# A change to a kernel

A Trainium2 kernel in raw Bass. Each change is traced through the code before it is run; then its result is given, and at the end why.

## The inputs

From the reference program:

~~~python
D_MODEL = 1024
BATCH = 1
SEQ = 1024
DEPTH = 2
DEC_BATCH = 1
DEC_SEQ = 1024
PAST_LEN = 128
N_MIXERS = 2
HEAD_DIM = 64
N_HEADS_A = 16
DILATIONS = ((128, 1), (512, 4), (2048, 16))
N_DIL = len(DILATIONS)
DIL_BLOCK_Q = 64
N_BUCKETS = 32
T5_MAX_DISTANCE = 1024
N_HEADS_B = 16
GRID_W = 64
NA_KH = 8
NA_KW = 16
NA_COL_BLOCK = 16
NA_KEY_COLS = NA_COL_BLOCK + NA_KW
N_GROUPS = 4
EXPERTS_PER_GROUP = 8
N_EXPERTS = N_GROUPS * EXPERTS_PER_GROUP
TOP_K = 2
D_EXPERT = 512
ALPHA = (2 * DEPTH) ** 0.25
BETA = (8 * DEPTH) ** -0.25
N_A_LAYERS = (DEPTH + 1) // 2
N_B_LAYERS = DEPTH // 2
LN_EPS = 1e-5
NEG_INF = -1e30
kernel_name = "hybrid_dilated_neighbourhood_hmoe_encoder"
_drawn_inputs = setup_inputs
def setup_inputs(seed: int = 0) -> dict:
    key = jax.random.key(seed)
    ks = jax.random.split(key, 17)
    f32 = jnp.float32
    def nrm(k, shape, scale):
        return jax.random.normal(k, shape, f32) * scale
    da = N_HEADS_A * HEAD_DIM
    db = N_HEADS_B * HEAD_DIM
    return {
        "x_prompt": nrm(ks[0], (BATCH, SEQ, D_MODEL), 1.0),
        "x_sample": nrm(ks[1], (DEC_BATCH, DEC_SEQ, D_MODEL), 1.0),
        "t5_table": nrm(ks[2], (N_BUCKETS, N_HEADS_A), 0.5),
        "w_qkv_a": nrm(ks[3], (N_A_LAYERS, D_MODEL, N_DIL * 3 * da), D_MODEL ** -0.5),
        "w_o_a": nrm(ks[4], (N_A_LAYERS, da, D_MODEL), BETA * da ** -0.5),
        "w_qkv_b": nrm(ks[5], (N_B_LAYERS, D_MODEL, 3 * db), D_MODEL ** -0.5),
        "w_o_b": nrm(ks[6], (N_B_LAYERS, db, D_MODEL), BETA * db ** -0.5),
        "rpb_b": nrm(ks[7], (N_B_LAYERS, N_HEADS_B, 2 * NA_KH - 1, 2 * NA_KW - 1), 0.5),
        "ln_g": 1.0 + nrm(ks[8], (DEPTH, 2, D_MODEL), 0.02),
        "ln_b": nrm(ks[9], (DEPTH, 2, D_MODEL), 0.02),
        "w_rg": nrm(ks[10], (DEPTH, D_MODEL, N_GROUPS), D_MODEL ** -0.5),
        "b_rg": nrm(ks[11], (DEPTH, N_GROUPS), 0.01),
        "w_re": nrm(ks[12], (DEPTH, D_MODEL, N_EXPERTS), D_MODEL ** -0.5),
        "b_re": nrm(ks[13], (DEPTH, N_EXPERTS), 0.01),
        "w1": nrm(ks[14], (DEPTH, N_EXPERTS, D_MODEL, D_EXPERT), D_MODEL ** -0.5),
        "w3": nrm(ks[15], (DEPTH, N_EXPERTS, D_MODEL, D_EXPERT), D_MODEL ** -0.5),
        "w2": nrm(ks[16], (DEPTH, N_EXPERTS, D_EXPERT, D_MODEL), BETA * D_EXPERT ** -0.5),
    }
def setup_inputs(seed=0):
    import zlib
    import numpy as np
    out = dict(_drawn_inputs(seed))
    spreads = {}
    factors = {'t5_table': 2.685, 'b_rg': 7.175, 'b_re': 6.652}
    for name, (base, spread) in spreads.items():
        noise = np.random.default_rng([zlib.crc32(name.encode()), seed]).standard_normal(out[name].shape)
        drawn = base * np.exp(spread * noise) if base else spread * noise
        out[name] = __import__('jax').numpy.asarray(drawn.astype(out[name].dtype))
    for name, factor in factors.items():
        out[name] = (out[name] * factor).astype(out[name].dtype)
    return out
~~~

## The kernel

This version passes the check below. Parts that the changes do not touch are left out, as marked.

~~~python
from contextlib import ExitStack, contextmanager
import math
import numpy as np
import concourse.bass as bass
from concourse import mybir
F32 = mybir.dt.float32
F32R = mybir.dt.float32r
BF16 = mybir.dt.bfloat16
I32 = mybir.dt.int32
U32 = mybir.dt.uint32
ALU = mybir.AluOpType
ACT = mybir.ActivationFunctionType
AX = mybir.AxisListType
P = 128
D = 1024
# ... lines 16 to 18 left out
TOKENS = N_SEQ * SEQ
TILES = TOKENS // P
SEQ_TILES = SEQ // P
HALF = 512
HEADS = 16
# ... lines 24 to 32 left out
GRID_H = SEQ // GRID_W
NA_KH = 8
NA_KW = 16
N_GROUPS = 4
PER_GROUP = 8
N_EXPERTS = N_GROUPS * PER_GROUP
TOP_K = 2
# ... lines 40 to 46 left out
BLOCKS = (TOKENS * TOP_K - N_EXPERTS) // P + N_EXPERTS
SLOTS = (BLOCKS + 1) * P
MAX_BLOCKS_OF_ONE = TOKENS // P
EXPERT_PIECES = 12
W13_PIECES = 8
W2_PIECES = 4
# ... lines 53 to 90 left out
def grid_tiles():
    out = []
    for i in range(GRID_H // 2):
        lo = min(max(2 * i - NA_KH // 2, 0), GRID_H - NA_KH)
# ... lines 95 to 112 left out
class Scratch:
    def __init__(self, nc):
        def dram(name, shape):
            return nc.dram_tensor(name, shape, F32, kind="Internal").ap()
        self.bias_rows = dram("bias_rows", (HEADS, N_ROW))
        self.bias_a = dram("bias_a", (HEADS, P, B_COLS))
        self.rpb_rows = dram("rpb_rows", (HEADS * (2 * NA_KH - 1), 2 * GRID_W - 1))
        self.rpb_raw = dram("rpb_raw", (HEADS, P, NA_TN * GRID_W))
        self.bias_b = dram("bias_b", (HEADS, P, (NA_TN + IN_TN) * GRID_W))
        self.qT = dram("qT", (N_SEQ * N_DIL, HEADS, 2, HD, SEQ))
        self.kT = dram("kT", (N_SEQ * N_DIL, HEADS, 2, HD, SEQ))
        self.v = dram("v", (N_SEQ * N_DIL, SEQ, D))
        self.o = dram("o", (N_DIL, PAIRS, TOKENS, OROW))
        self.x1 = dram("x1", (TOKENS, D))
        self.x2 = dram("x2", (TOKENS, D))
        self.ys = dram("ys", (SLOTS, D))
# ... lines 129 to 131 left out
    def sem(name):
        taken.append(nc.alloc_semaphore(f"{tag}_{name}"))
        return taken[-1]
# ... lines 135 to 139 left out
def project_qkv(nc, tag, x, w, ident, classes, qT, kT, v, clear=(), bias=None):
    with ExitStack() as ctx:
        def sb(name, shape, dt=F32):
            return ctx.enter_context(nc.sbuf_tensor(f"{tag}_{name}", shape, dt))
        sem = ctx.enter_context(phase_semaphores(nc, tag))
        n_g = len(classes)
        PASSES = SEQ // HALF
        KH = KC // 2
        COLS = HALF // 2
        PRODUCTS = 7
        W_RING, RAW_RING, BANKS, ROWS = 3, 5, 6, 5
# ... lines 151 to 166 left out
        w_hi = sb("w_hi", [P, W_RING, KH, COLS], F32R)
        w_lo = sb("w_lo", [P, W_RING, KH, COLS], F32R)
# ... lines 169 to 173 left out
        x_loaded = [sem(f"x_loaded{i}") for i in range(ROWS)]
# ... lines 175 to 233 left out
        with nc.Block() as block:
# ... lines 235 to 434 left out
            def _(act):
# ... lines 436 to 465 left out
                def finish(p):
# ... lines 467 to 471 left out
                    for u in range(2):
# ... lines 473 to 477 left out
                        low = low_units(n) + 2 * (m - 3) + u
# ... lines 479 to 632 left out
class BiasWork:
    def __init__(self, scratch, rpb, c_edge, c_inner):
        self.scratch, self.rpb, self.c_edge, self.c_inner = scratch, rpb, c_edge, c_inner
def bias_rows(nc, t5_table, c_bucket, stored_rows):
    with ExitStack() as ctx:
        sem = ctx.enter_context(phase_semaphores(nc, "br"))
# ... lines 639 to 664 left out
def dilated_attention(nc, ident, scratch):
# ... lines 666 to 682 left out
    with ExitStack() as ctx:
        def sb(name, shape, dt=F32):
            return ctx.enter_context(nc.sbuf_tensor(f"da_{name}", shape, dt))
        sem = ctx.enter_context(phase_semaphores(nc, "da"))
# ... lines 687 to 708 left out
        summed = sem("summed")
# ... lines 710 to 910 left out
def first(t):
    return isinstance(t, int) and t == 0
def row_broadcast(row):
    return bass.AP(row.tensor, row.offset, [[0, P], [1, row.shape[-1]]])
def merge_and_norm(nc, tag, n_g, x, w_o, gain, shift, w_rg, b_rg, w_re, b_re, ident, logits, scratch):
# ... lines 916 to 921 left out
    with ExitStack() as ctx:
        def sb(name, shape, dt=F32):
            return ctx.enter_context(nc.sbuf_tensor(f"{tag}_{name}", shape, dt))
        def ps(name, shape):
            return ctx.enter_context(nc.psum_tensor(f"{tag}_{name}", shape, F32))
        sem = ctx.enter_context(phase_semaphores(nc, tag))
# ... lines 928 to 932 left out
        gain_sb = sb("gain", [P, D])
        shift_sb = sb("shift", [P, D])
        o_in = sb("o_in", [P, 2, n_g, PAIRS * OROW])
        x_in = sb("x_in", [P, 2, D])
        low = sb("low", [P, HEADS])
        gap, part, mass, weight = (sb(n, [P, n_g, HEADS]) for n in ("gap", "part", "mass", "weight"))
        total = sb("total", [P, HEADS])
# ... lines 940 to 950 left out
        x1 = sb("x1", [P, 2, D])
# ... lines 952 to 959 left out
        x_loaded = [sem(f"x_loaded{i}") for i in range(2)]
# ... lines 961 to 980 left out
        with nc.Block() as block:
# ... lines 982 to 1131 left out
            def _(dve):
# ... lines 1133 to 1137 left out
                def weigh_first(t):
# ... lines 1139 to 1151 left out
                    dve.tensor_tensor(by_branch(gap[:]), by_pair(low[:]).unsqueeze(1).to_broadcast([P, n_g, PAIRS, 2]),
                                      stat(u, 0), ALU.subtract).then_inc(gapped, 1)
                def weigh_rest(t):
# ... lines 1155 to 1158 left out
                    dve.tensor_tensor(by_branch(mass[:]), by_branch(part[:]), stat(u, 1), ALU.mult).then_inc(massed, 1)
# ... lines 1160 to 1163 left out
                    dve.reciprocal(inverse[:], total[:]).then_inc(inverted, 1)
                    dve.wait_ge(inverted, t + 1)
                    dve.tensor_tensor(weight[:], part[:], inverse[:].unsqueeze(1).to_broadcast([P, n_g, HEADS]),
                                      ALU.mult).then_inc(weighted, 1)
# ... lines 1168 to 1182 left out
                def lo(t):
# ... lines 1184 to 1188 left out
                def add_residual(t):
                    dve.wait_ge(x_loaded[t % 2], 16 * (t // 2 + 1))
# ... lines 1191 to 1197 left out
                def measure(t):
                    u = t % 2
                    for h in range(2):
                        dve.wait_ge(added, 2 * t + h + 1)
                        dve.bn_stats(stats[:, h, :], res[:, bass.ts(h, HALF)]).then_inc(halves, 1)
                    dve.wait_ge(halves, 2 * t + 2)
                    dve.sem_inc(stepped, 1)
# ... lines 1205 to 1208 left out
                def centre(t):
                    u = t % 2
                    dve.wait_ge(guessed, t + 1)
                    dve.scalar_tensor_tensor(out=check[:], in0=mean_var[:, u, 1:2], scalar=guess[:, u],
                                             in1=guess[:, u], op0=ALU.mult, op1=ALU.mult).then_inc(checked, 1)
# ... lines 1214 to 1217 left out
                    dve.scalar_tensor_tensor(out=centred[:], in0=res[:], scalar=mean_var[:, u, 0:1], in1=gain_sb[:],
                                             op0=ALU.subtract, op1=ALU.mult).then_inc(gained, 1)
                def finish(t):
                    u = t % 2
                    dve.wait_ge(checked, t + 1)
                    dve.tensor_scalar(fix[:], check[:], -0.5, 1.5, ALU.mult, ALU.add).then_inc(fixed, 1)
                    dve.wait_ge(fixed, t + 1)
                    dve.tensor_tensor(rstd[:], guess[:, u], fix[:], ALU.mult).then_inc(rooted, 1)
# ... lines 1226 to 1230 left out
                    dve.scalar_tensor_tensor(out=x1[:, u], in0=centred[:], scalar=rstd[:], in1=shift_sb[:],
                                             op0=ALU.mult, op1=ALU.add).then_inc(x1_done, 1)
# ... lines 1233 to 1270 left out
class Routing:
    def __init__(self, ctx, nc, tag):
        def sb(name, shape, dt=F32):
            return ctx.enter_context(nc.sbuf_tensor(f"{tag}_{name}", shape, dt))
        self.logits = sb("logits", [P, TILES, N_GROUPS + N_EXPERTS])
        self.gates = sb("gates", [P, TILES, TOP_K])
        self.slots = sb("slots", [P, TILES, TOP_K], U32)
        self.tokens = sb("tokens", [P, BLOCKS + 2], U32)
# ... lines 1279 to 1288 stand in the diff
        self.w2_loaded = [sem(f"w2_loaded{i}") for i in range(W2_PIECES // 2)]
    def load_w13(self, eng, e, side, i):
        w = (self.w1, self.w3)[i // 2][bass.ds(e, 1), (i % 2) * HALF:(i % 2 + 1) * HALF, :]
        at = side * W13_PIECES + 2 * i
        dst = self.w13_raw[:, at:at + 2, :] if isinstance(at, int) else self.w13_raw[:, bass.ds(at, 2), :]
        return eng.dma_start(dst.rearrange("p a (k f) -> p (a k) f", k=2),
                             w.rearrange("a (k p) f -> p (a k) f", p=P))
    def split_first(self, act, pieces):
        for p in pieces:
            if p % 2 == 0:
                act.wait_ge(self.w13_loaded[p // 2], 32)
            act.activation(self.w_hi[:, p, :], self.w13_raw[:, p, :], ACT.Copy)
    def load_w2(self, eng, e, i):
        src = self.w2[bass.ds(e, 1), 2 * i * P:2 * (i + 1) * P, :].rearrange("a (k p) n -> p (a k) n", p=P)
        return eng.dma_start(self.w2_raw[:, 2 * i:2 * i + 2, :], src)
def route_tokens(nc, tag, routing, weights, const, scratch):
    with ExitStack() as ctx:
        def sb(name, shape, dt=F32):
            return ctx.enter_context(nc.sbuf_tensor(f"{tag}_{name}", shape, dt))
        sem = ctx.enter_context(phase_semaphores(nc, tag))
        T, G, N, E, B = TILES, N_GROUPS, PER_GROUP, N_EXPERTS, BLOCKS + 1
# ... lines 1310 to 1320 left out
        in_group, rank, one1, one2, either, base_in, picked = (sb(n, [P, T, N]) for n in (
# ... lines 1322 to 1327 left out
        n_rows, ends, starts, passed = (sb(n, [P, E]) for n in ("n_rows", "ends", "starts", "passed"))
        passed_by = sb("passed_by", [P, 2])
        expert_side = sb("expert_side", [1, 2, B])
        expert, side = expert_side[:, 0], expert_side[:, 1]
        change, used, new, count, fetch, ahead, after, pack = (sb(n, [1, B]) for n in (
            "change", "used", "new", "count", "fetch", "ahead", "after", "pack"))
        term = sb("term", [1, B - 1])
        total = sb("total", [1, 1])
# ... lines 1336 to 1342 left out
        bounded, expert_turned, expert_copied = sem("bounded"), sem("expert_turned"), sem("expert_copied")
# ... lines 1344 to 1357 left out
        with nc.Block() as block:
            @block.sync
            def _(sp):
                loaded = weights.w13_loaded
                for i in range(len(loaded)):
                    sp.sem_inc(loaded[i], 16)
                    weights.load_w13(sp, 0, 0, i).then_inc(loaded[i], 16)
                for i in range(len(loaded)):
                    sp.wait_ge(loaded[i], 32)
                    weights.load_w13(sp, 1, 1, i).then_inc(loaded[i], 16)
            @block.tensor
            def _(pe):
# ... lines 1370 to 1375 left out
                pe.wait_ge(bounded, 1)
# ... lines 1377 to 1386 left out
                done.then_inc(inverted, 1)
            @block.scalar
            def _(act):
                act.wait_ge(shifted, 1)
# ... lines 1391 to 1399 stand in the diff
                                   ).then_inc(tokens_marked, 1)
            @block.gpsimd
            def _(pool):
                steps_done = [0]
                def link(ins):
                    steps_done[0] += 1
                    ins.then_inc(table_chain, 1)
                    pool.wait_ge(table_chain, steps_done[0])
                def put(row, values):
                    link(pool.tensor_copy(routing.table[:, row, :], values))
# ... lines 1410 to 1418 stand in the diff
                link(pool.tensor_tensor(new[:], change[:], used[:], ALU.mult))
                link(pool.tensor_scalar(count[:], expert, 1.0, float(E), ALU.add, ALU.min))
                link(pool.tensor_scalar(fetch[:], count[:], float(E - 2), None, ALU.is_le))
                link(pool.tensor_tensor(fetch[:], fetch[:], new[:], ALU.mult))
                link(pool.tensor_scalar(ahead[:], count[:], 1.0, float(E - 1), ALU.add, ALU.min))
                link(pool.tensor_scalar(after[:], count[:], float(E - 1), None, ALU.min))
# ... lines 1425 to 1429 left out
                put(routing.PACK, pack[:])
                put(routing.SIDE, expert_side[:, 1])
                put(routing.FETCH, fetch[:])
                put(routing.AHEAD, ahead[:])
# ... lines 1434 to 1439 stand in the diff
                def link(ins):
                    steps_done[0] += 1
                    ins.then_inc(chain, 1)
                    dve.wait_ge(chain, steps_done[0])
                def tt(out, a, b, op):
                    link(dve.tensor_tensor(out, a, b, op))
# ... lines 1446 to 1454 left out
                dve.tensor_tensor(g_shift[:], g_log, wide(o["g_max"], G), ALU.subtract).then_inc(shifted, 1)
# ... lines 1456 to 1464 left out
                dve.tensor_tensor(o["gap"], o["max2"], o["max1"], ALU.subtract).then_inc(shifted, 1)
# ... lines 1466 to 1468 left out
                flat = [x[:].rearrange("p e t -> p (e t)") for x in (running, resets, ps_total)]
                link(dve.tensor_tensor_scan(flat[0], flat[1], flat[2], 0.0, ALU.mult, ALU.add))
                link(dve.tensor_scalar(n_rows[:], running[:, :, T - 1], 1.0, P - 1.0, ALU.max, ALU.add))
                link(dve.tensor_copy(rows_u[:], n_rows[:]))
# ... lines 1473 to 1478 stand in the diff
                tt(base[:], ps_less[:], base[:], ALU.add)
                tt(of_group[:], base[:].rearrange("p t (g n) -> p t g n", g=G), by_group(g_one[:]), ALU.mult)
                link(dve.tensor_reduce(base_in[:], of_group[:].rearrange("p t g n -> p t n g"), AX.X, ALU.add))
                for k, which in enumerate((one1, one2)):
                    tt(picked[:], which[:], base_in[:], ALU.mult)
                    link(dve.tensor_reduce(slot[:, :, k], picked[:], AX.X, ALU.add))
                link(dve.tensor_copy(routing.slots[:], slot[:]))
                link(dve.tensor_scalar(slot_bits[:, 0], routing.slots[:], 7, None, ALU.logical_shift_right))
                link(dve.tensor_scalar(slot_bits[:, 1], routing.slots[:], P - 1, None, ALU.bitwise_and))
                link(dve.tensor_copy(block_of[:], slot_bits[:, 0]))
                link(dve.tensor_copy(offset[:], slot_bits[:, 1]))
# ... lines 1490 to 1499 stand in the diff
                                      iota[:].unsqueeze(1).unsqueeze(1).to_broadcast([P, T // PARTS, TOP_K, P]),
                                      offset[:, ts].unsqueeze(3).to_broadcast([P, T // PARTS, TOP_K, P]), ALU.is_equal
                                      ).then_inc(offsets_marked, 1)
                dve.wait_ge(exped, 1)
                link(dve.tensor_reduce(o["g_sum"], g_exp[:], AX.X, ALU.add))
# ... lines 1505 to 1513 left out
def experts(nc, tag, routing, weights, ident, scratch):
    with ExitStack() as ctx:
        def sb(name, shape, dt=F32):
            return ctx.enter_context(nc.sbuf_tensor(f"{tag}_{name}", shape, dt))
        def ps(name, shape):
# ... lines 1519 to 1524 stand in the diff
        w13_raw, w2_raw = weights.w13_raw, weights.w2_raw
        w_hi = weights.w_hi
        w2_high = sb("w2_high", [P, W2_PIECES, D], F32R)
        w_lo = sb("w_lo", [P, EXPERT_PIECES, D], F32R)
        x_row = sb("x_row", [P, D])
# ... lines 1530 to 1541 left out
        w13_loaded, w2_loaded = weights.w13_loaded, weights.w2_loaded
        picked = sem("picked")
        stepped = sem("stepped")
        x_loaded = sem("x_loaded")
        x_turned = sem("x_turned")
        x_hi = sem("x_hi")
        x_lo = sem("x_lo")
# ... lines 1549 to 1554 stand in the diff
        w2_used = sem("w2_used")
        gated = sem("gated")
        hidden_done = sem("hidden_done")
        h_turned = sem("h_turned")
        h_hi = sem("h_hi")
        h_lo = sem("h_lo")
# ... lines 1561 to 1566 stand in the diff
            return eng.value_load(at, min_val=0, max_val=most)
        class Block:
            def __init__(self, eng, b):
                word = entry(eng, routing.PACK, b, 1024 * N_EXPERTS + 16 * N_EXPERTS + 15)
# ... lines 1571 to 1580 stand in the diff
            @block.sync
            def _(sp):
                def load_w13(e, side, loads_before, lo_before):
                    for i in range(W13_LOADS):
                        sp.wait_ge((w1_lo, w3_lo)[i // 2], lo_before + 2 * (i % 2) + 2)
                        sp.wait_ge(w13_loaded[i], 16 * loads_before + 16)
                        weights.load_w13(sp, e, side, i).then_inc(w13_loaded[i], 16)
# ... lines 1588 to 1593 left out
                    sp.wait_ge(y_done, 2 * b + 4)
                    sp.dma_start(scratch.ys[bass.ds(b * P, P), :], y[:]).then_inc(y_stored, 16)
                def body(b, at):
                    store_y(b - 2)
                    next_w13(b, at.count)
# ... lines 1599 to 1607 stand in the diff
                    sp.wait_ge(w13_loaded[i], 16 * N_EXPERTS + 16)
            @block.tensor
            def _(pe):
                pe.sem_inc(x_turned, 2)
                pe.sem_inc(w13_used, W13_PIECES)
                pe.sem_inc(w2_used, W2_PIECES)
                pe.sem_inc(h_turned, 1)
                def turn_x(b):
                    pe.wait_ge(x_loaded, 16 * b + 16)
# ... lines 1617 to 1622 left out
                def products(out, stationary, moving, k_first, k_last):
                    hi, lo = stationary
# ... lines 1625 to 1628 left out
                def up(b, n):
                    pe.wait_ge(x_lo, 2 * b + 2)
                    pe.wait_ge(hidden_done, b + 1)
                    for p in range(W13_PIECES):
                        pe.wait_ge((w1_lo, w3_lo)[p // W1_PIECES], W1_PIECES * (n + 1) + p % W1_PIECES + 1)
# ... lines 1634 to 1640 left out
                def down(b, n):
                    pe.wait_ge(h_lo, b + 1)
                    pe.wait_ge(y_done, 2 * b + 2)
                    for k in range(FC):
                        pe.wait_ge(w2_lo, W2_PIECES * (n + 1) + k + 1)
# ... lines 1646 to 1662 left out
                def body(b, at):
                    up(b, at.count)
                    turn_x(b + 1)
                    down(b - 1, at.before)
                    turn_h(b)
# ... lines 1668 to 1670 left out
            def split_w13(eng, b, n, side, pieces, part):
                for p in pieces:
                    at = side * W13_PIECES + p
                    raw = w13_raw[:, p, :] if first(b) else w13_raw[:, bass.ds(at, 1), :].rearrange("p a n -> p (a n)")
                    if part == "hi":
                        if p % 2 == 0:
                            eng.wait_ge(w13_loaded[p // 2], 16 * n + 16)
                        eng.wait_ge(w13_used, W13_PIECES * b + p + 1)
                        eng.activation(w_hi[:, p, :], raw, ACT.Copy).then_inc(w13_hi, 1)
                    else:
                        eng.wait_ge(w13_hi, W13_PIECES * n + p + 1)
                        eng.tensor_tensor(w_lo[:, p, :], raw, w_hi[:, p, :].bitcast(F32), ALU.subtract
                                          ).then_inc((w1_lo, w3_lo)[p // W1_PIECES], 1)
            @block.scalar
            def _(act):
                act.sem_inc(w13_hi, 2 * W13_PIECES)
                act.sem_inc(w2_hi, W2_PIECES)
# ... lines 1688 to 1690 left out
                def silu(b):
                    act.wait_ge(w13_used, W13_PIECES * b + W13_PIECES + 4)
                    act.wait_ge(h_turned, b + 1)
                    act.activation(gate[:], ps_gate[:], ACT.Silu).then_inc(gated, 1)
                def x_parts(b):
                    for h in range(2):
                        act.wait_ge(x_turned, 2 * b + h + 3)
                        act.wait_ge(w13_used, W13_PIECES * b + W13_PIECES)
                        act.activation(xT_hi[:, 4 * h:4 * h + 4, :], ps_x[:, h], ACT.Copy).then_inc(x_hi, 1)
                def split_w2(b, n):
                    for k in range(W2_PIECES):
                        if k % 2 == 0:
                            act.wait_ge(w2_loaded[k // 2], 16 * n)
                        act.wait_ge(w2_used, W2_PIECES * b + k + 1)
                        act.activation(w2_high[:, k, :], w2_raw[:, k, :], ACT.Copy).then_inc(w2_hi, 1)
                def h_parts(b):
                    act.wait_ge(h_turned, b + 2)
                    act.wait_ge(w2_used, W2_PIECES * b + W2_PIECES)
# ... lines 1709 to 1719 left out
                def body(b, at):
                    h_parts(b - 1)
                    block_of(b, at)
# ... lines 1723 to 1725 left out
            def _(dve):
                dve.sem_inc(y_done, 2)
                dve.sem_inc(w1_lo, 2 * W1_PIECES)
                dve.sem_inc(w2_lo, 2 * W2_PIECES)
                dve.sem_inc(hidden_done, 1)
                def multiply(b):
                    dve.wait_ge(gated, b + 1)
                    dve.wait_ge(w13_used, W13_PIECES * b + 2 * W13_PIECES)
                    dve.tensor_tensor(gate[:], gate[:], ps_up[:], ALU.mult).then_inc(hidden_done, 1)
# ... lines 1735 to 1740 left out
                def outputs(b):
                    dve.wait_ge(y_stored, 16 * b + 16)
                    dve.wait_ge(w2_used, W2_PIECES * b + 2 * W2_PIECES)
                    for h in range(2):
                        dve.tensor_copy(y[:, bass.ts(h, HALF)], ps_y[:, h, :]).then_inc(y_done, 1)
                def h_parts(b):
                    dve.wait_ge(h_hi, b + 1)
                    dve.tensor_tensor(hT_lo[:], ps_h[:], hT_hi[:].bitcast(F32), ALU.subtract).then_inc(h_lo, 1)
                def split_w2(b, n):
                    for k in range(W2_PIECES):
                        p = W13_PIECES + k
                        dve.wait_ge(w2_hi, W2_PIECES * n + k + 1)
                        dve.tensor_tensor(w_lo[:, p, :], w2_raw[:, k, :], w2_high[:, k, :].bitcast(F32), ALU.subtract
                                          ).then_inc(w2_lo, 1)
                def block_of(b, at):
                    with dve.If(at.next_new > 0):
                        split_w13(dve, b + 1, at.count + at.next_new, at.next_side, range(W1_PIECES), "lo")
                    multiply(b)
                    x_parts(b + 1)
                    with dve.If(at.new > 0):
                        split_w2(b, at.count)
# ... lines 1762 to 1767 stand in the diff
                    block_of(b, at)
                    outputs(b - 1)
                    h_parts(b)
                over_blocks(dve, body)
                outputs(used_blocks(dve) - 1)
            @block.gpsimd
# ... lines 1774 to 1779 stand in the diff
                    pool.wait_ge(picked, b + 1)
                    pool.sem_inc(stepped, 1)
                    pool.indirect_dma_start(out=x_row[:], out_offset=None, in_=scratch.x1,
                                            in_offset=bass.IndirectOffsetOnAxis(ap=column[:, 0:1], axis=0)
                                            ).then_inc(x_loaded, 16)
                def next_w2(b, n):
                    after = entry(pool, routing.AFTER, b, N_EXPERTS - 1)
                    for i in range(W2_LOADS):
                        pool.wait_ge(w2_lo, W2_PIECES * (n + 1) + 2 * i + 2)
                        weights.load_w2(pool, after, i).then_inc(w2_loaded[i], 16)
                def body(b, at):
                    with pool.If(at.next_new > 0):
                        split_w13(pool, b + 1, at.count + at.next_new, at.next_side, range(W1_PIECES, W13_PIECES), "lo")
                    gather_x(b + 2)
                    with pool.If(at.new > 0):
# ... lines 1795 to 1809 stand in the diff
        def sb(name, shape, dt=F32):
            return ctx.enter_context(nc.sbuf_tensor(f"{tag}_{name}", shape, dt))
# ... lines 1812 to 1818 stand in the diff
        stats = sb("stats", [P, 2, 6])
        mean_var = sb("mean_var", [P, 2, 2])
        power = sb("power", [P, 1])
        guess = sb("guess", [P, 2, 1])
        check, fix, rstd = (sb(n, [P, 1]) for n in ("check", "fix", "rstd"))
        centred = sb("centred", [P, D])
# ... lines 1825 to 1831 stand in the diff
        weighted = sem("weighted")
        summed = sem("summed")
        halves = sem("halves")
        aggregated = sem("aggregated")
        var_done = sem("var_done")
# ... lines 1837 to 1839 left out
        rooted = sem("rooted")
        gained = sem("gained")
        done_rows = sem("done_rows")
        stepped = sem("stepped")
        stored = [sem(f"stored{i}") for i in range(2)]
# ... lines 1845 to 1857 stand in the diff
                def gather(t):
                    if t >= RING:
                        pool.wait_ge(summed, 2 * (t - RING) + 2)
                    for k in range(TOP_K):
                        pool.indirect_dma_start(out=y_in[:, t % RING, k, :], out_offset=None, in_=scratch.ys,
                                                in_offset=bass.IndirectOffsetOnAxis(
                                                    ap=routing.slots[:, t, k:k + 1], axis=0)
                                                ).then_inc(gathered[t % RING], 16)
# ... lines 1866 to 1874 left out
            def _(act):
                act.activation(alphas[:], ident[:], ACT.Copy, scale=ALPHA).then_inc(alphas_done, 1)
                def weigh(t):
                    if t >= 2:
                        act.wait_ge(summed, 2 * (t - 2) + 2)
# ... lines 1880 to 1890 left out
                for i in range(2):
                    act.wait_ge(stored[i], 16 * (TILES // 2))
            @block.tensor
            def _(pe):
                pe.wait_ge(alphas_done, 1)
# ... lines 1896 to 1904 stand in the diff
                    for h in range(2):
                        for k in range(TOP_K):
                            done = pe.matmul(ps_r[:, t % SETS, h, :], weights[:, t % 2, k, :],
                                             y_in[:, t % RING, k, bass.ts(h, HALF)], start=False, stop=(k == TOP_K - 1))
                        done.then_inc(summed, 1)
            @block.vector
            def _(dve):
                def measure(t):
                    u = t % 2
                    for h in range(2):
                        dve.wait_ge(summed, 2 * t + h + 1)
                        dve.bn_stats(stats[:, h, :], ps_r[:, t % SETS, h, :]).then_inc(halves, 1)
                    dve.wait_ge(halves, 2 * t + 2)
                    dve.sem_inc(stepped, 1)
# ... lines 1919 to 1922 left out
                def normalise(t):
                    u = t % 2
                    dve.wait_ge(guessed, t + 1)
                    dve.scalar_tensor_tensor(out=check[:], in0=mean_var[:, u, 1:2], scalar=guess[:, u],
                                             in1=guess[:, u], op0=ALU.mult, op1=ALU.mult).then_inc(checked, 1)
                    if t >= 1:
                        dve.wait_ge(done_rows, t)
                    dve.scalar_tensor_tensor(out=centred[:], in0=ps_r[:, t % SETS].rearrange("p h n -> p (h n)"),
                                             scalar=mean_var[:, u, 0:1], in1=gain_sb[:], op0=ALU.subtract,
                                             op1=ALU.mult).then_inc(gained, 1)
                    dve.wait_ge(checked, t + 1)
                    dve.tensor_scalar(fix[:], check[:], -0.5, 1.5, ALU.mult, ALU.add).then_inc(fixed, 1)
                    dve.wait_ge(fixed, t + 1)
                    dve.tensor_tensor(rstd[:], guess[:, u], fix[:], ALU.mult).then_inc(rooted, 1)
# ... lines 1937 to 1940 left out
                    dve.scalar_tensor_tensor(out=x2[:, u], in0=centred[:], scalar=rstd[:], in1=shift_sb[:],
                                             op0=ALU.mult, op1=ALU.add).then_inc(done_rows, 1)
                dve.wait_ge(const_loaded, 32)
# ... lines 1944 to 1948 left out
def grid_attention(nc, ident, scratch):
# ... lines 1950 to 1958 left out
    with ExitStack() as ctx:
        def sb(name, shape, dt=F32):
            return ctx.enter_context(nc.sbuf_tensor(f"ga_{name}", shape, dt))
        sem = ctx.enter_context(phase_semaphores(nc, "ga"))
# ... lines 1963 to 1983 left out
        summed = sem("summed")
# ... lines 1985 to 1989 left out
        with nc.Block() as block:
# ... lines 1991 to 2000 left out
            def _(sp):
# ... lines 2002 to 2006 left out
                for u in range(len(units)):
                    hp, s = units[u]
                    if u >= 2:
                        sp.wait_ge(summed, (u - 1) * JOBS)
# ... lines 2011 to 2025 left out
            def _(pe):
# ... lines 2027 to 2053 left out
                def outputs(j):
# ... lines 2055 to 2067 left out
                    done.then_inc(summed, 1)
# ... lines 2069 to 2078 left out
            def _(dve):
                dve.memset(q_top[HD:P, :, 0, :], 0.0).then_inc(q_zeroed, 1)
                dve.memset(q_top[0:HD, :, 1, :], 0.0).then_inc(q_zeroed, 1)
                def add_bias(j):
# ... lines 2083 to 2091 left out
                    dve.sem_inc(stepped, 1)
# ... lines 2093 to 2097 left out
                def place(j):
                    u, i, head, c0, n, col = work[j]
                    dve.wait_ge(summed, j + 1)
# ... lines 2101 to 2109 left out
            def _(act):
# ... lines 2111 to 2122 left out
                def copy(j):
                    u, i, head, c0, n, col = work[j]
                    if j >= 2:
                        act.wait_ge(summed, j - 1)
# ... lines 2127 to 2140 left out
class Constants:
    def __init__(self, ctx, nc, ident):
        def sb(name, shape, dt=F32):
            return ctx.enter_context(nc.sbuf_tensor(f"const_{name}", shape, dt))
        self.ident = ident
        self.iota = sb("iota", [P, P])
        self.token = sb("token", [P, TILES])
        self.raw = sb("raw", [P, P])
        self.less = sb("less", [P, P], F32R)
        self.ones = sb("ones", [P, P], F32R)
        self.ones_row = sb("ones_row", [P, N_EXPERTS])
        self.first_row = sb("first_row", [P, 1])
        self.turns = sb("turns", [P, N_EXPERTS])
def load_constants(nc, const, c_ident, c_iota, c_token, c_less, c_first_row, c_turns):
    loaded, filled = nc.alloc_semaphore("const_loaded"), nc.alloc_semaphore("const_filled")
    with nc.Block() as block:
        @block.sync
        def _(sp):
            sp.dma_start(const.raw[:], c_less).then_inc(loaded, 16)
            sp.dma_start(const.ident[:], c_ident).then_inc(loaded, 16)
            sp.dma_start(const.iota[:], c_iota).then_inc(loaded, 16)
            sp.dma_start(const.token[:], c_token).then_inc(loaded, 16)
            sp.dma_start(const.first_row[:], c_first_row).then_inc(loaded, 16)
            sp.dma_start(const.turns[:], c_turns).then_inc(loaded, 16)
# ... lines 2165 to 2171 left out
        def _(dve):
            dve.memset(const.ones_row[:], 1.0).then_inc(filled, 1)
def build(nc, a, y):
    scratch = Scratch(nc)
    with nc.sbuf_tensor("ident", [P, P], F32) as ident, ExitStack() as kept:
        const = Constants(kept, nc, ident)
        load_constants(nc, const, a["c_ident"], a["c_iota"], a["c_token"], a["c_less"], a["c_first_row"],
                       a["c_turns"])
        def finish_layer(tag, layer, n_g, x, w_o, out):
            with ExitStack() as ctx:
                routing = Routing(ctx, nc, tag)
                merge_and_norm(nc, f"{tag}_mn", n_g, x, w_o, a["ln_g"][layer, 0], a["ln_b"][layer, 0],
# ... lines 2184 to 2193 stand in the diff
                    clear=(scratch.ys,), bias=bias)
        dilated_attention(nc, ident, scratch)
        finish_layer("a", 0, N_DIL, a["x"], a["w_o_a"][0], scratch.x2)
        project_qkv(nc, "qb", scratch.x2, a["w_qkv_b"][0], ident, (1,), scratch.qT, scratch.kT, scratch.v)
        grid_attention(nc, ident, scratch)
        finish_layer("b", 1, 1, scratch.x2, a["w_o_b"][0], y)
def kernel(x_prompt, x_sample, t5_table, w_qkv_a, w_o_a, w_qkv_b, w_o_b, rpb_b, ln_g, ln_b,
# ... lines 2201 to 2203 left out
    arrays = dict(
        x=np.concatenate([np.asarray(x_prompt)[0], np.asarray(x_sample)[0]]),
        t5_table=t5_table, w_qkv_a=w_qkv_a, w_o_a=w_o_a, w_qkv_b=w_qkv_b, w_o_b=w_o_b, rpb_b=rpb_b, ln_g=ln_g,
        ln_b=ln_b, w_rg=w_rg, b_rg=b_rg, w_re=w_re, b_re=b_re, w1=w1, w3=w3, w2=w2, **small_constants())
# ... lines 2208 to 2215 left out
~~~

## The check

Each version is built for the chip and then run in the instruction-level simulator with its race detector on. The run must end, and the outputs must be finite and agree with the reference within bounds. A version can fail by a data race, a semaphore race, a deadlock, NaN or inf, wrong values, a read of memory that it has not written, or a refusal by the build. The simulator fills memory that was never written with NaN and refuses most reads of bytes that still belong to an earlier tile.

## Change 1, to the kernel above

~~~diff
--- before.py
+++ after.py
@@ -1279,10 +1279,10 @@
         self.table = sb("table", [1, 6, BLOCKS + 1], I32)
         (self.PACK, self.TOTAL, self.SIDE, self.FETCH, self.AHEAD, self.AFTER) = range(6)
 class ExpertWeights:
-    def __init__(self, ctx, nc, tag, w1, w3, w2):
+    def __init__(self, lasting, ctx, nc, tag, w1, w3, w2):
         sem = ctx.enter_context(phase_semaphores(nc, f"{tag}_raw"))
         self.w1, self.w3, self.w2 = w1, w3, w2
-        self.w13_raw = ctx.enter_context(nc.sbuf_tensor(f"{tag}_w13_raw", [P, 2 * W13_PIECES, D], F32))
+        self.w13_raw = lasting.enter_context(nc.sbuf_tensor(f"{tag}_w13_raw", [P, 2 * W13_PIECES, D], F32))
         self.w2_raw = ctx.enter_context(nc.sbuf_tensor(f"{tag}_w2_raw", [P, W2_PIECES, D], F32))
         self.w_hi = ctx.enter_context(nc.sbuf_tensor(f"{tag}_w_hi", [P, W13_PIECES, D], F32R))
         self.w13_loaded = [sem(f"w13_loaded{i}") for i in range(W13_PIECES // 2)]
@@ -1391,9 +1391,10 @@
                 act.activation(g_exp[:], g_shift[:], ACT.Exp).then_inc(exped, 1)
                 act.wait_ge(shifted, 2)
                 act.activation(one["gap_exp"][:], one["gap"][:], ACT.Exp).then_inc(exped, 1)
-                weights.split_first(act, range(W13_PIECES))
+                weights.split_first(act, range(W13_PIECES - 2))
                 act.wait_ge(expert_turned, 1)
                 act.activation(expert_side[:], ps_expert[:], ACT.Copy).then_inc(expert_copied, 1)
+                weights.split_first(act, range(W13_PIECES - 2, W13_PIECES))
                 act.wait_ge(blocks_marked, 1)
                 for t in range(T):
                     act.activation(token_at[:, t], at_block[:, t], ACT.Copy, scale=token[:, t:t + 1]
@@ -1410,9 +1411,6 @@
                 link(pool.memset(routing.table[:], 0))
                 link(pool.memset(change[:, 0:1], 1.0))
                 link(pool.memset(pack[:], 0.0))
-                pool.wait_ge(weights.w13_loaded[W13_PIECES // 2 - 1], 32)
-                for i in range(W2_PIECES // 2):
-                    weights.load_w2(pool, 0, i).then_inc(weights.w2_loaded[i], 16)
                 pool.wait_ge(expert_copied, 1)
                 link(pool.tensor_scalar(used[:], expert, float(E), None, ALU.is_lt))
                 link(pool.tensor_tensor(change[:, 1:B], expert_side[:, 0, 1:B], expert_side[:, 0, 0:B - 1], ALU.subtract))
@@ -1434,6 +1432,9 @@
                 put(routing.AFTER, after[:])
                 link(pool.tensor_scalar(total[:], ends[0:1, E - 1:E], 1.0 / P, None, ALU.mult))
                 link(pool.tensor_copy(routing.table[:, routing.TOTAL, 0:1], total[:]))
+                pool.wait_ge(weights.w13_loaded[W13_PIECES // 2 - 1], 32)
+                for i in range(W2_PIECES // 2):
+                    weights.load_w2(pool, 0, i).then_inc(weights.w2_loaded[i], 16)
             @block.vector
             def _(dve):
                 steps_done = [0]
@@ -1473,6 +1474,10 @@
                 link(dve.tensor_scalar(rows_u[:], rows_u[:], 8191 - (P - 1), None, ALU.bitwise_and))
                 link(dve.tensor_copy(n_rows[:], rows_u[:]))
                 link(dve.tensor_tensor_scan(ends[:], const.ones_row[:], n_rows[:], 0.0, ALU.mult, ALU.add))
+                tt(passed[:], ends[:], const.first_row[:].to_broadcast([P, E]), ALU.is_le)
+                link(dve.tensor_reduce(passed_by[:, 0:1], passed[:], AX.X, ALU.add))
+                tt(passed[:], passed[:], const.turns[:], ALU.mult)
+                dve.tensor_reduce(passed_by[:, 1:2], passed[:], AX.X, ALU.add).then_inc(bounded, 1)
                 tt(starts[:], ends[:], n_rows[:], ALU.subtract)
                 tt(base[:], running[:].rearrange("p e t -> p t e"), over_tiles(starts[:]), ALU.add)
                 dve.wait_ge(counted, 2)
@@ -1490,10 +1495,6 @@
                 dve.tensor_tensor(at_block[:], iota[:, 0:B].unsqueeze(1).unsqueeze(1).to_broadcast([P, T, TOP_K, B]),
                                   block_of[:].unsqueeze(3).to_broadcast([P, T, TOP_K, B]), ALU.is_equal
                                   ).then_inc(blocks_marked, 1)
-                tt(passed[:], ends[:], const.first_row[:].to_broadcast([P, E]), ALU.is_le)
-                link(dve.tensor_reduce(passed_by[:, 0:1], passed[:], AX.X, ALU.add))
-                tt(passed[:], passed[:], const.turns[:], ALU.mult)
-                dve.tensor_reduce(passed_by[:, 1:2], passed[:], AX.X, ALU.add).then_inc(bounded, 1)
                 for h in range(PARTS):
                     ts = bass.ts(h, T // PARTS)
                     dve.tensor_tensor(at_offset[:, ts],
@@ -1519,6 +1520,7 @@
             return ctx.enter_context(nc.psum_tensor(f"{tag}_{name}", shape, F32))
         sem = ctx.enter_context(phase_semaphores(nc, tag))
         FC = D_EXPERT // P
+        CHUNK = 11
         W13_LOADS = W13_PIECES // 2
         W1_PIECES = W13_PIECES // 2
         W2_LOADS = W2_PIECES // 2
@@ -1549,6 +1551,7 @@
         w13_hi = sem("w13_hi")
         w1_lo = sem("w1_lo")
         w3_lo = sem("w3_lo")
+        w3_first = sem("w3_first")
         w13_used = sem("w13_used")
         w2_hi = sem("w2_hi")
         w2_lo = sem("w2_lo")
@@ -1561,6 +1564,7 @@
         y_done = sem("y_done")
         y_stored = sem("y_stored")
         all_stored = sem("all_stored")
+        rows_loaded = sem("rows_loaded")
         table = routing.table
         def entry(eng, row, b, most):
             at = table[0:1, row, b:b + 1] if isinstance(b, int) else table[0:1, row, bass.ds(b, 1)]
@@ -1571,10 +1575,14 @@
                 self.used, self.new, self.next_new = word & 1, (word >> 1) & 1, (word >> 2) & 1
                 self.next_side, self.count, self.before = (word >> 3) & 1, (word >> 4) & 63, word >> 10
         def over_blocks(eng, body, start=1):
+            with eng.Fori(start, N_EXPERTS) as b:
+                body(b, Block(eng, b))
             total = used_blocks(eng)
-            with eng.Fori(start, BLOCKS) as b:
-                with eng.If(total > b):
-                    body(b, Block(eng, b))
+            for low in range(N_EXPERTS, BLOCKS, CHUNK):
+                with eng.If(total > low):
+                    with eng.Fori(low, min(low + CHUNK, BLOCKS)) as b:
+                        with eng.If(total > b):
+                            body(b, Block(eng, b))
         def used_blocks(eng):
             return eng.value_load(table[0:1, routing.TOTAL, 0:1], min_val=N_EXPERTS, max_val=BLOCKS)
         with nc.Block() as block:
@@ -1599,9 +1607,17 @@
                 sp.sem_inc(y_stored, 16)
                 next_w13(1, Block(sp, 1).count)
                 over_blocks(sp, body, 2)
+                def load_rows(tiles):
+                    for t in tiles:
+                        sp.dma_start(w13_raw[:, t, :], scratch.x1[bass.ts(t, P), :]).then_inc(rows_loaded, 16)
                 total = used_blocks(sp)
+                sp.wait_ge(w1_lo, W1_PIECES * (N_EXPERTS + 2))
+                sp.wait_ge(w3_lo, W1_PIECES * (N_EXPERTS + 2))
+                load_rows(range(10))
                 store_y(total - 2)
+                load_rows(range(10, TILES))
                 store_y(total - 1)
+                sp.wait_ge(rows_loaded, 16 * TILES)
                 sp.wait_ge(y_stored, 16 * total + 16)
                 sp.sem_inc(all_stored, 1)
                 for i in range(W13_LOADS):
@@ -1762,6 +1778,9 @@
                 at = Block(dve, 0)
                 split_w13(dve, 0, at.count, 0, range(W1_PIECES), "lo")
                 x_parts(0)
+                for p in range(W1_PIECES, W13_PIECES):
+                    dve.tensor_tensor(w_lo[:, p, :], w13_raw[:, p, :], w_hi[:, p, :].bitcast(F32), ALU.subtract
+                                      ).then_inc(w3_first, 1)
                 block_of(0, at)
                 h_parts(0)
                 def body(b, at):
@@ -1774,6 +1793,12 @@
             def _(pool):
                 pool.sem_inc(w3_lo, 2 * W1_PIECES)
                 def gather_x(b):
+                    if first(b):
+                        pool.indirect_dma_start(out=x_row[:], out_offset=None, in_=scratch.x1,
+                                                in_offset=bass.IndirectOffsetOnAxis(ap=routing.tokens[:, 0:1], axis=0)
+                                                ).then_inc(x_loaded, 16)
+                        pool.sem_inc(picked, 1)
+                        return
                     pool.wait_ge(x_turned, 2 * b + 2)
                     src = routing.tokens[:, b:b + 1] if isinstance(b, int) else routing.tokens[:, bass.ds(b, 1)]
                     pool.tensor_copy(column[:], src).then_inc(picked, 1)
@@ -1795,15 +1820,17 @@
                         next_w2(b, at.count)
                 gather_x(0)
                 at = Block(pool, 0)
-                split_w13(pool, 0, at.count, 0, range(W1_PIECES, W13_PIECES), "lo")
                 gather_x(1)
+                for i in range(W13_PIECES - W1_PIECES):
+                    pool.wait_ge(w3_first, i + 1)
+                    pool.sem_inc(w3_lo, 1)
                 body(0, at)
                 over_blocks(pool, body)
                 pool.wait_ge(x_loaded, 16 * used_blocks(pool) + 32)
                 pool.sem_inc(stepped, 1)
                 for i in range(W2_LOADS):
                     pool.wait_ge(w2_loaded[i], 16 * (N_EXPERTS + 1))
-def sum_and_norm(nc, tag, routing, gain, shift, ident, out, scratch):
+def sum_and_norm(nc, tag, routing, x1, gain, shift, ident, out, scratch):
     RING = 8
     SETS = 4
     with ExitStack() as ctx:
@@ -1812,7 +1839,6 @@
         sem = ctx.enter_context(phase_semaphores(nc, tag))
         gain_sb = sb("gain", [P, D])
         shift_sb = sb("shift", [P, D])
-        x1 = sb("x1", [P, RING, D])
         y_in = sb("y_in", [P, RING, TOP_K, D])
         alphas = sb("alphas", [P, P])
         weights = sb("weights", [P, 2, TOP_K, P])
@@ -1825,7 +1851,6 @@
         x2 = sb("x2", [P, 2, D])
         ps_r = ctx.enter_context(nc.psum_tensor(f"{tag}_ps_r", [P, SETS, 2, HALF], F32))
         const_loaded = sem("const_loaded")
-        x1_loaded = [sem(f"x1_loaded{i}") for i in range(RING)]
         gathered = [sem(f"gathered{i}") for i in range(RING)]
         ready = sem("ready")
         alphas_done = sem("alphas_done")
@@ -1845,13 +1870,8 @@
         with nc.Block() as block:
             @block.sync
             def _(sp):
-                for t in range(TILES):
-                    if t >= RING:
-                        sp.wait_ge(summed, 2 * (t - RING) + 2)
-                    sp.dma_start(x1[:, t % RING, :], scratch.x1[bass.ts(t, P), :]).then_inc(x1_loaded[t % RING], 16)
-                    if t == 1:
-                        sp.dma_start(gain_sb[:], row_broadcast(gain)).then_inc(const_loaded, 16)
-                        sp.dma_start(shift_sb[:], row_broadcast(shift)).then_inc(const_loaded, 16)
+                sp.dma_start(gain_sb[:], row_broadcast(gain)).then_inc(const_loaded, 16)
+                sp.dma_start(shift_sb[:], row_broadcast(shift)).then_inc(const_loaded, 16)
             @block.gpsimd
             def _(pool):
                 pool.memset(power[:], -0.5).then_inc(ready, 1)
@@ -1896,9 +1916,8 @@
                 for t in range(TILES):
                     if t >= SETS:
                         pe.wait_ge(gained, t - SETS + 1)
-                    pe.wait_ge(x1_loaded[t % RING], 16 * (t // RING + 1))
                     for h in range(2):
-                        pe.matmul(ps_r[:, t % SETS, h, :], alphas[:], x1[:, t % RING, bass.ts(h, HALF)],
+                        pe.matmul(ps_r[:, t % SETS, h, :], alphas[:], x1[:, t, bass.ts(h, HALF)],
                                   start=True, stop=False)
                     pe.wait_ge(weighted, 2 * t + 2)
                     pe.wait_ge(gathered[t % RING], 16 * TOP_K * (t // RING + 1))
@@ -2184,10 +2203,10 @@
                                a["w_rg"][layer], a["b_rg"][layer], a["w_re"][layer], a["b_re"][layer],
                                ident, routing.logits, scratch)
                 with ExitStack() as held:
-                    weights = ExpertWeights(held, nc, f"{tag}_ex", a["w1"][layer], a["w3"][layer], a["w2"][layer])
+                    weights = ExpertWeights(ctx, held, nc, f"{tag}_ex", a["w1"][layer], a["w3"][layer], a["w2"][layer])
                     route_tokens(nc, f"{tag}_rt", routing, weights, const, scratch)
                     experts(nc, f"{tag}_ex", routing, weights, ident, scratch)
-                sum_and_norm(nc, f"{tag}_sn", routing, a["ln_g"][layer, 1], a["ln_b"][layer, 1], ident, out, scratch)
+                sum_and_norm(nc, f"{tag}_sn", routing, weights.w13_raw, a["ln_g"][layer, 1], a["ln_b"][layer, 1], ident, out, scratch)
         bias = BiasWork(scratch, a["rpb_b"][0], a["c_edge"], a["c_inner"])
         bias_rows(nc, a["t5_table"], a["c_bucket"], scratch.bias_rows)
         project_qkv(nc, "qa", a["x"], a["w_qkv_a"][0], ident, TOKEN_CLASSES, scratch.qT, scratch.kT, scratch.v,
~~~

### Trace

1. The diff, in order.
   - `ExpertWeights`: `w13_raw` (16 × 1024 fp32, 64 KiB a partition) enters the layer's stack instead of `held`.
   - ACT in routing: `split_first` is cut into pieces 0..5 and 6..7 around the copy of `ps_expert`.
   - Pool in routing: the two `load_w2` calls and their wait move to the end.
   - DVE in routing: the `passed` / `passed_by` / `bounded` group moves up, just after `ends`.
   - `experts`: `CHUNK`, semaphores `w3_first` and `rows_loaded`; `over_blocks` becomes one plain loop plus guarded chunks.
   - SP: at the end 16 DMAs load `scratch.x1` into `w13_raw`.
   - DVE makes `w_lo[4..7]` for block 0 and Pool relays it to `w3_lo`.
   - Pool: `gather_x(0)` uses `routing.tokens[:, 0:1]` directly.
   - `sum_and_norm`: the `x1` ring, its loads and `x1_loaded` go; PE reads the passed tensor.

2. Lifetime of `w13_raw`. It is entered after the semaphores and before `w2_raw` and `w_hi`. Leaving `held` frees `w_hi`, then `w2_raw`; both lie later in order, so nothing is freed beneath a live tensor. In `sum_and_norm` the 32 KiB ring is replaced by the 64 KiB tensor. With `y_in` 64, `x2` 8, gain, shift and `centred` 12 KiB and small tiles, the printed sum is near 150 KiB of about 208. Space closes.

3. Moved `bounded`. Inputs: `ends` comes from a linked scan, `first_row` and `turns` from constants. The first three instructions are linked; the last increments `bounded`, and `passed` is not rewritten. Could PE now write `ps_expert` while DVE reads `ps_less` in the same bank? Formerly `bounded` came after that read. `ps_less` is added to `base`, a [P, T, E] shape: 16 × 32 × 4 = 2048 bytes, a whole bank. The Trainium skill says a matmul output lies in one bank, so a 2048-byte tensor made by a full-width matmul fills a bank and `ps_expert` sits elsewhere. The allocation lines are left out, as are PE's lines around `pe.wait_ge(bounded, 1)`; nothing printed shows a reliance on `bounded` for the block marks, which ACT waits for through `blocks_marked`.

4. ACT in routing. Can `act.wait_ge(expert_turned, 1)` before pieces 6 and 7 form a cycle? It needs PE, which needs `bounded`, which DVE now gives before its `exped` wait; ACT's `exped` increments precede it anyway. Piece 6 waits `w13_loaded[3]` at 32: 16 by `sem_inc`, 16 by the load of expert 0. The next load on that semaphore is issued only after SP sees 32, so mixed completions cannot fill the count. Pieces 6 and 7 are written inside the same Block. Closed.

5. Pool in routing. `pool.tensor_scalar(total[:], ends...)` is reached after `expert_copied`, which follows `bounded`, which follows the linked `ends`. The `w2` loads still add 16 to each `w2_loaded`; the first reader waits `16 * n` with n = 1. Later loads wait on `w2_lo`. Moving them changes no count.

6. Block 0's low parts. DVE reads `w_hi[4..7]` without a wait on `w13_hi`; is it ready? All eight pieces come from `split_first` in the preceding Block, and `act.sem_inc(w13_hi, 16)` had already made the old wait (8 + p + 1, at most 16) immediate. Expert 0's raw pieces landed before `split_first` read them. `w3_lo` starts at 8; Pool waits `w3_first` at 1, 2, 3, 4 and raises it to 9..12. PE with n = 1 waits 8 + (p % 4) + 1 = 9..12. Matches.

7. Overwrites after that. Pool's first own write to `w_lo[4]` waits `w13_hi`, which ACT gives after `w13_used`, which PE gives after consuming the piece. SP's reload of side 0 waits `w3_lo`, which follows DVE's reads. Both are ordered.

8. Start-up cycle? Pool now does `gather_x(1)` before relaying. It waits `x_turned` at 4: 2 initial plus 2 from turning block 0, which needs only `gather_x(0)`. `up(0)` waits `x_lo`, so the turn precedes it. DVE's `x_parts(0)` needs the same turn; ACT's wait `w13_used` at 8 is met initially. No cycle.

9. `gather_x(0)`. Its DMA reads `tokens`, finished in the routing Block, and writes a fresh `x_row`. `picked` becomes 1; `gather_x(1)` copies `column`, makes 2 and waits 2. DMA 0 does not read `column`, so that copy cannot race. For b = 2 the wait at 6 means block 1 was turned, hence its gather landed. The missing `stepped` increment has no printed waiter. A strided one-column offset is also the form given by `routing.slots[:, t, k:k + 1]`. The final x count keeps the same number of gathers.

10. `over_blocks`. TOKENS is 2048, so BLOCKS = 4064 // 128 + 32 = 63. `n_rows` is at least 1 before rounding, so every expert takes a block and total is at least 32; the unguarded 1..31 (SP 2..31) is valid. Chunks are 32..42, 43..53, 54..62, each inner trip guarded by `total > b`. Middle example total = 50: the second chunk runs 43..49, the third is skipped. Total = 63 reaches 62. No trip is lost or repeated.

11. SP's `load_rows` into `w13_raw`. SP waits `w1_lo` and `w3_lo` at 4 × 34 = 136. `w1_lo`: 8 initial + 32 experts × 4 = 136. `w3_lo`: 8 + 4 relayed + 31 × 4 = 136. Thus every low split has finished. Each low split waits `w13_hi`, so ACT's raw reads are done; ACT waited `w13_loaded` at `16 * n + 16`, at n = 32 equal to 528, the whole count. The earlier loads have therefore landed and no reader remains. Issue order on the queue is not relied on.

12. Can that wait deadlock? SP's loop ends with `store_y(total - 3)`. The latest split, for block total − 1, runs in trip total − 2, before that trip's outputs. DVE's preceding `outputs(total - 4)` needs stores 0..total − 5, already issued. For PE, ACT and Pool likewise nothing needs `store_y(total - 2)` before that split. After the first ten rows SP stores total − 2, then six rows, then total − 1; `rows_loaded` reaches 256 and is waited in full, so partial completion increments do no harm.

13. `sum_and_norm`. PE reads `x1[:, t]`, t = 0..15, exactly the slots loaded. The DMAs landed before SP left the experts Block. fp32 against fp32 `alphas` is unchanged in type. The dropped `summed` waits on SP guarded only the removed ring; `y_in` still has Pool's own wait. `const_loaded` still reaches 32.

14. Forecast: no fault is found in the printed lines. The riskiest new access is the row load over `w13_raw`, closed by the two waits at `W1_PIECES * (N_EXPERTS + 2)` and by `sp.wait_ge(rows_loaded, 16 * TILES)`. The remaining doubt is the hidden PE code after `bounded` and the nested loops in the build. A pass is expected.

Verdict before the run: it passes the check (chance of passing: 84 in 100).

### Result

The version passed the check. It also gave the right result on a Trainium2 chip.

## Why change 1 passed

A near version failed with a semaphore race:

~~~text
SemaphoreRace: Pool (I-38705) increments semaphore 116:a_ex_w3_lo from 12 to 13 and is not ordered after SP (I-34936)'s wait for it >= 10, which can be met by DVE (I-37889) (incremented it to 10) and also by this update: on hardware the wait may pass after either.
~~~

From that version to this one:

~~~diff
--- before.py
+++ after.py
@@ -1552,4 +1552,5 @@
         w1_lo = sem("w1_lo")
         w3_lo = sem("w3_lo")
+        w3_first = sem("w3_first")
         w13_used = sem("w13_used")
         w2_hi = sem("w2_hi")
@@ -1778,5 +1779,7 @@
                 split_w13(dve, 0, at.count, 0, range(W1_PIECES), "lo")
                 x_parts(0)
-                split_w13(dve, 0, at.count, 0, range(W1_PIECES, W13_PIECES), "lo")
+                for p in range(W1_PIECES, W13_PIECES):
+                    dve.tensor_tensor(w_lo[:, p, :], w13_raw[:, p, :], w_hi[:, p, :].bitcast(F32), ALU.subtract
+                                      ).then_inc(w3_first, 1)
                 block_of(0, at)
                 h_parts(0)
@@ -1819,4 +1822,7 @@
                 at = Block(pool, 0)
                 gather_x(1)
+                for i in range(W13_PIECES - W1_PIECES):
+                    pool.wait_ge(w3_first, i + 1)
+                    pool.sem_inc(w3_lo, 1)
                 body(0, at)
                 over_blocks(pool, body)
~~~

The riskiest place is the first four rises of `w3_lo`. It starts at 8, and block 0 takes it to 12. In the near version DVE made those four increments itself, through `split_w13(dve, 0, ...)`, while Pool makes the later ones.

The message names the pair: SP's wait for >= 10 can be met by DVE's step to 10 or by Pool's step from 12 to 13, and Pool's step is not ordered after that wait. SP's wait is `lo_before + 2 * (i % 2) + 2`, 8 + 2 for i = 2, guarding the reload of raw pieces 4 and 5. By the printed waits, Pool's block-1 piece 4 needs ACT's `w13_hi`, which needs PE to have used block 0's piece 4, and PE waits `w3_lo` only at 9 for that. Pool could then supply the 10 before DVE has read piece 5.

In the passing version DVE increments only `w3_first`. Pool does `pool.wait_ge(w3_first, i + 1)` and `pool.sem_inc(w3_lo, 1)` before its own splits, so one engine raises `w3_lo` in program order and 10 means two finished DVE pieces. The rule is that a wait must not be meetable by another engine's increment that is ordered neither after the wait nor after the increments that the wait counts. The near version on a chip: not run.

The trace in hindsight. The forecast was right. Step 11's sentence "Each low split waits `w13_hi`" is false. DVE's four low pieces 4..7 for block 0 have no such wait, as step 6 itself says; ACT's raw reads for them ended in the preceding Block, so the conclusion of step 11 stands. Step 6 came closest to the risk: "Pool waits `w3_first` at 1, 2, 3, 4 and raises it to 9..12" states the relay correctly, but never asks why DVE does not raise `w3_lo` itself, so the risk that the relay removes stayed unnamed; step 7 treats only the data order. Step 14 ranked the row load as riskiest; its count, 8 + 32 × 4 = 136, recounts correctly. Step 3's bank placement rested on left-out allocation and PE lines, and the result gives no sign of a conflict there. The doubts of step 14 about the nested loops in the build and the hidden PE code are settled for this run.

To carry over. When part of a split moves to another engine, list every engine that increments its semaphore: a threshold wait must not be reachable through a later increment by a second engine that is ordered neither after it nor after the increments that it counts, and relaying through one engine, before its own increments, orders the later increments after the counted ones.
